# A change to a kernel

A Trainium2 kernel in Tile for eight cores. Each change is traced through the code before it is run; then its result is given, and at the end why.

## The inputs

From the reference program:

~~~python
D_MODEL = 1024
BATCH = 1
SEQ = 256
DEPTH = 2
N_MIXERS = 4
RMS_EPS = 1e-6
HEAD_DIM = 64
N_BUCKETS = 32
MAX_DISTANCE = 1024
N_BIAS_HEADS = D_MODEL // HEAD_DIM
POOL_WINDOWS = (2, 4, 8, 16)
N_POOL_GROUPS = len(POOL_WINDOWS)
POOL_GROUP = D_MODEL // N_POOL_GROUPS
DIL_PAIRS = ((128, 1), (512, 4), (2048, 16))
DIL_HEADS = D_MODEL // HEAD_DIM
DIFF_HEADS = D_MODEL // (2 * HEAD_DIM)
Q_BLOCK = 128
GQA_Q_HEADS = D_MODEL // HEAD_DIM
GQA_KV_HEADS = 4
GQA_WINDOW = 128
D_FF = 7 * D_MODEL // 2
N_EXPERTS = 8
TOP_K = 2
kernel_name = "hybrid_interleaved_encoder"
_drawn_inputs = setup_float32
def setup_float32(seed: int = 0) -> dict:
    key = jax.random.key(0)
    ks = jax.random.split(key, 24)
    f32 = jnp.float32
    def nrm(k, shape, scale):
        return jax.random.normal(k, shape, f32) * scale
    n_a = len(range(0, DEPTH, N_MIXERS))
    n_b = len(range(1, DEPTH, N_MIXERS))
    n_c = len(range(2, DEPTH, N_MIXERS))
    n_d = len(range(3, DEPTH, N_MIXERS))
    n_f = len(range(0, DEPTH, 2))
    n_m = len(range(1, DEPTH, 2))
    D = D_MODEL
    n_dil = len(DIL_PAIRS)
    gqa_cols = (GQA_Q_HEADS + 2 * GQA_KV_HEADS) * HEAD_DIM
    return {
        "x": nrm(ks[0], (BATCH, SEQ, D), 1.0),
        "rel_bias": nrm(ks[1], (N_BUCKETS, N_BIAS_HEADS), 0.5),
        "norm_mix": 1.0 + nrm(ks[2], (DEPTH, D), 0.1),
        "norm_ffn": 1.0 + nrm(ks[3], (DEPTH, D), 0.1),
        "norm_final": 1.0 + nrm(ks[4], (D,), 0.1),
        "a_w_in": nrm(ks[5], (n_a, D, D), D ** -0.5),
        "a_w_group": nrm(ks[6], (n_a, N_POOL_GROUPS, POOL_GROUP, POOL_GROUP), POOL_GROUP ** -0.5),
        "a_scale": 1.0 + nrm(ks[7], (n_a, D), 0.1),
        "a_w_out": nrm(ks[8], (n_a, D, D), D ** -0.5),
        "b_w_in": nrm(ks[9], (n_b, D, n_dil * 3 * DIL_HEADS * HEAD_DIM), D ** -0.5),
        "b_w_out": nrm(ks[10], (n_b, DIL_HEADS * HEAD_DIM, D), (DIL_HEADS * HEAD_DIM) ** -0.5),
        "c_w_in": nrm(ks[11], (n_c, D, 3 * D), D ** -0.5),
        "c_lambda": nrm(ks[12], (n_c, 4, HEAD_DIM), 0.1),
        "c_subln": 1.0 + nrm(ks[13], (n_c, 2 * HEAD_DIM), 0.1),
        "c_w_out": nrm(ks[14], (n_c, D, D), D ** -0.5),
        "d_w_in": nrm(ks[15], (n_d, D, gqa_cols), D ** -0.5),
        "d_sink": nrm(ks[16], (n_d, GQA_Q_HEADS), 1.0),
        "d_w_out": nrm(ks[17], (n_d, GQA_Q_HEADS * HEAD_DIM, D), (GQA_Q_HEADS * HEAD_DIM) ** -0.5),
        "f_w_gate_up": nrm(ks[18], (n_f, D, 2 * D_FF), D ** -0.5),
        "f_w_down": nrm(ks[19], (n_f, D_FF, D), D_FF ** -0.5),
        "m_router": nrm(ks[20], (n_m, D, N_EXPERTS), D ** -0.5),
        "m_w_gate_up": nrm(ks[21], (n_m, N_EXPERTS, D, 2 * D_FF), D ** -0.5),
        "m_w_down": nrm(ks[22], (n_m, N_EXPERTS, D_FF, D), D_FF ** -0.5),
    }
def setup_float32(seed=0):
    import zlib
    import numpy as np
    out = dict(_drawn_inputs(seed))
    spreads = {}
    factors = {}
    for name, (base, spread) in spreads.items():
        noise = np.random.default_rng([zlib.crc32(name.encode()), seed]).standard_normal(out[name].shape)
        drawn = base * np.exp(spread * noise) if base else spread * noise
        out[name] = __import__('jax').numpy.asarray(drawn.astype(out[name].dtype))
    for name, factor in factors.items():
        out[name] = (out[name] * factor).astype(out[name].dtype)
    return out
def setup_inputs():
    return {k: jnp.asarray(v).astype(jnp.bfloat16) for k, v in setup_float32(0).items()}
~~~

## The kernel

This version passes the check below.

~~~python
import math
import numpy as np
import ml_dtypes
import concourse.bass as bass
from concourse import mybir
BF = mybir.dt.bfloat16
F32 = mybir.dt.float32
ALU = mybir.AluOpType
ACT = mybir.ActivationFunctionType
AX = mybir.AxisListType
GROUPS = [list(range(8))]
EPS = 1e-6
NS = 96
NEG = -1e30
def input_shard_spec():
    ax = ("core_a", "core_b", "hbm")
    return {
        "a_w_in": (None, None, ax),
        "a_w_group": (None, ("core_a", "core_b"), "hbm", None),
        "a_scale": (None, ("core_a", "core_b")),
        "a_w_out": (None, ("core_a", "core_b"), None),
        "b_w_out": (None, ax, None),
        "f_w_down": (None, ax, None),
        "m_w_gate_up": (None, ax, None, None),
        "m_w_down": (None, ax, None, None),
        "rel_bias": (None, ax),
    }
def _tok_of_pos():
    pos = np.arange(256)
    a, b, i = pos // 64, (pos // 16) % 4, pos % 16
    return 16 * i + 4 * b + a
def _bucket(rel):
    half, max_exact = 16, 8
    n = np.abs(rel)
    big = max_exact + (
        np.log(np.maximum(n, 1).astype(np.float32) / np.float32(max_exact))
        / np.float32(math.log(1024 / max_exact)) * np.float32(half - max_exact)
    ).astype(np.int32)
    big = np.minimum(big, half - 1)
    return np.where(rel > 0, half, 0) + np.where(n < max_exact, n, big)
def _constants():
    bf = ml_dtypes.bfloat16
    tok = _tok_of_pos()
    c = {}
    pm = np.zeros((8, 128, 2, 256), np.float32)
    for core in range(8):
        w = (2, 4, 8, 16)[core // 2]
        for pos in range(256):
            s = tok[pos]
            lo, hi = max(s - w // 2, 0), min(s + w - w // 2, 256)
            col = np.zeros(256, np.float32)
            col[lo:hi] = 1.0 / (hi - lo)
            col[s] -= 1.0
            pm[core, :, :, pos] = 32 * col.reshape(2, 128).T
    c["pm"] = pm.astype(bf)
    mask = np.zeros((128, 2, 512), np.float32)
    for t in range(2):
        q = np.arange(128) + 128 * t
        k = np.arange(256)
        kt = np.arange(128) + 128 * t
        mask[:, t, 0:256] = np.where(np.abs(tok[k][None] - tok[q][:, None]) <= 64, 0, NEG)
        mask[:, t, 256:384] = np.where(kt[None] // 64 == q[:, None] // 64, 0, NEG)
        mask[:, t, 384:512] = np.where(kt[None] // 16 == q[:, None] // 16, 0, NEG)
    c["mask"] = mask.astype(bf)
    oh = np.zeros((32, 512), np.float32)
    m = np.arange(511)
    oh[_bucket(m - 255), m] = 1.0
    c["oh"] = oh.astype(bf)
    perm = np.zeros((256, 256), np.float32)
    perm[255 - tok, np.arange(256)] = 1.0
    c["perm"] = perm.reshape(2, 128, 256).transpose(1, 0, 2).astype(bf)
    idx = np.arange(128)
    pack = np.zeros((128, 448), np.float32)
    pack[:, 0:128] = np.eye(128)
    pack[:, 128:256] = idx[:, None] < idx[None]
    pack[:, 256:384] = (idx[:, None] % 16 == idx[None] % 16) / 1024.0
    for p in range(128):
        pack[p, 384 + p % 16] = 1.0
        pack[p, 416 + 16 + p % 16] = 1.0
    c["pack"] = pack.astype(bf)
    return c
def kernel(tc, ins, outs):
    nc = tc.nc
    out = outs[0]
    consts = {k: nc.inline_tensor(v, name="k_" + k) for k, v in _constants().items()}
    scratch = nc.dram_tensor("hankel", [2, 512], BF)
    from contextlib import ExitStack
    with ExitStack() as es:
        cpool = es.enter_context(tc.sbuf_pool(name="cpool", bufs=1))
        gu = es.enter_context(tc.sbuf_pool(name="gu", bufs=1))
        xp = es.enter_context(tc.sbuf_pool(name="xp", bufs=1))
        wk = es.enter_context(tc.sbuf_pool(name="wk", bufs=2))
        ps = es.enter_context(tc.psum_pool(name="ps", bufs=5))
        nm = es.enter_context(tc.psum_pool(name="nm", bufs=1))
        recv = [xp.tile([128, 1024], BF, name=f"recv{t}") for t in range(2)]
        hall = [xp.tile([128, 8, 128], BF, name=f"hall{t}") for t in range(2)]
        hN = [xp.tile([128, 8, 128], BF, name=f"hN{t}") for t in range(2)]
        gcol = xp.tile([128, 2], F32, name="gcol")
        shared = [t[:] for t in (*recv, *hall, *hN, gcol)]
        def load(shape, dt, src, name, pool, eng=None):
            t = pool.tile(shape, dt, name=name)
            (eng or nc.sync).dma_start(out=t[:], in_=src)
            return t
        queue, spare = [], [0.0]
        DEP = mybir.DependencyInfo(mybir.DependencyClass.Sync, mybir.DependencyReason.DATA)
        def stream(dst, src, us):
            queue.append((dst, src, us))
        def release(us, after=None):
            us += spare[0]
            while queue and queue[0][2] <= us:
                dst, src, t = queue.pop(0)
                d = nc.sync.dma_start(out=dst, in_=src)
                if after is not None:
                    tc.add_manual_dep(d.ins, after.ins.name, DEP, reason="window")
                    after = None
                us -= t
            spare[0] = min(us, 0.8)
        ET = mybir.EngineType
        with (tc.collective(replica_groups=GROUPS, shared_outs=shared, sems=17) as cc,
              tc.manual_schedule(engines={ET.PE, ET.Activation, ET.DVE, ET.Pool, ET.SP})):
            early1, early2 = ExitStack(), ExitStack()
            ep = early1.enter_context(tc.sbuf_pool(name="ep", bufs=1))
            e2 = early2.enter_context(tc.sbuf_pool(name="e2", bufs=1, side="right"))
            ones = cpool.tile([128, 128], BF, name="ones")
            nc.vector.memset(ones[:], 1.0)
            half = cpool.tile([128, 2], F32, name="half")
            nc.vector.memset(half[:], -0.5)
            tab = cpool.tile([128, 2], F32, name="tab")
            nc.scalar.activation(out=tab[:], in_=half[:], func=ACT.Exp)
            xs = ep.tile([128, 2, 1024], BF, name="xs")
            nc.sync.dma_start(out=xs[:, 0, :], in_=ins["x"][0, 0:128, :])
            nc.sync.dma_start(out=xs[:, 1, :], in_=ins["x"][0, 128:256, :])
            pack = load([128, 448], BF, consts["pack"][:], "pack", cpool)
            idb, lt, sel = pack[:, 0:128], pack[:, 128:256], pack[:, 384:448].rearrange("p (h m) -> p h m", h=2)
            small = ep.tile([10, 128], BF, name="small")
            nc.scalar.dma_start(out=small[0:8, :], in_=ins["norm_mix"][0].rearrange("(k p) -> k p", p=128))
            nc.scalar.dma_start(out=small[8:10, :], in_=ins["a_scale"][0].rearrange("(k p) -> k p", p=128))
            rb = load([32, 2], BF, ins["rel_bias"][:, :], "rb", ep, nc.scalar)
            oh = load([32, 512], BF, consts["oh"][:], "oh", ep, nc.scalar)
            pid = nc.sync.partition_id()
            pm = load([128, 2, 256], BF, consts["pm"][bass.ds(pid, 1)][0], "pm", ep)
            win = load([128, 8, 128], BF, ins["a_w_in"][0].rearrange("(k p) c -> p k c", p=128), "win", ep)
            perm = load([128, 2, 256], BF, consts["perm"][:], "perm", ep)
            wgr = load([128, 256], BF, ins["a_w_group"][0, 0], "wgr", ep)
            wao = ep.tile([128, 2, 1024], BF, name="wao")
            for o in range(2):
                nc.sync.dma_start(out=wao[:, o, :], in_=ins["a_w_out"][0, o * 128:(o + 1) * 128, :])
            xob = ep.tile([128, 2, 128], BF, name="xob")
            xr = ins["x"][0].rearrange("(p b t s) (j f) -> t b s j p f", p=16, b=4, t=2, s=2, j=8)
            core_b = pid % 4
            core_a = pid // 4
            for t in range(2):
                nc.sync.dma_start(out=xob[:, t, :], in_=xr[t][bass.ds(core_b, 1), bass.ds(core_a, 1)][0, 0])
            gn = []
            for i, v in enumerate((ins["norm_ffn"][0], ins["norm_mix"][1], ins["norm_ffn"][1], ins["norm_final"][:])):
                t = cpool.tile([128, 128], BF, name=f"gn{i}")
                nc.sync.dma_start(out=t[:], in_=v.rearrange("(j f) -> j f", j=8).unsqueeze(1).to_broadcast([8, 16, 128]))
                gn.append(t)
            mask = load([128, 2, 512], BF, consts["mask"][:], "mask", ep)
            fgu = ep.tile([128, 8, 2, 448], BF, name="fgu")
            fsrc = ins["f_w_gate_up"][0].rearrange("(k p) f -> p k f", p=128)
            for k in range(0, 8, 2):
                for h in range(2):
                    stream(fgu[:, k:k + 2, h, :], fsrc[:, k:k + 2, bass.ds(pid * 448 + 3584 * h, 448)], 0.695)
            fdn = ep.tile([112, 4, 1024], BF, name="fdn")
            for o in range(4):
                stream(fdn[:, o, :], ins["f_w_down"][0, o * 112:(o + 1) * 112, :], 0.695)
            wrb = ep.tile([128, 8, 8], BF, name="wrb")
            stream(wrb[:], ins["m_router"][0].rearrange("(k p) e -> p k e", p=128), 0.45)
            wqkv = e2.tile([128, 8, 9, 128], BF, name="wqkv")
            bsrc = ins["b_w_in"][0].rearrange("(k p) (s f) -> p k s f", p=128, s=9)
            for g in range(3):
                for k in range(0, 8):
                    stream(wqkv[:, k, 3 * g:3 * g + 3], bsrc[:, k, 3 * g:3 * g + 3, bass.ds(pid * 128, 128)], 0.55)
            wbo = e2.tile([128, 1024], BF, name="wbo")
            stream(wbo[:], ins["b_w_out"][0], 0.78)
            wgu = []
            msrc = ins["m_w_gate_up"][0, 0].rearrange("(k p) f -> p k f", p=128)
            def load_gu(c, pool):
                wgu.append([pool.tile([128, 8, 512], BF, name=f"wgu{c}_{h}", tag=f"wgu{c}_{h}") for h in range(2)])
                for h in range(2):
                    for k in range(0, 8, 2):
                        stream(wgu[c][h][:, k:k + 2, :], msrc[:, k:k + 2, h * 3584 + c * 512: h * 3584 + (c + 1) * 512], 0.794)
            for c in range(5):
                load_gu(c, gu)
            dsrc = ins["m_w_down"][0, 0].rearrange("(f p) d -> p f d", p=128)
            wdn = []
            def load_wdn(pool, tile=None):
                i = len(wdn)
                q, f = i // 14, 2 * (i % 14)
                t = pool.tile([128, 2, 512], BF, name=f"wdn{i}")[:] if tile is None else tile
                stream(t, dsrc[:, f:f + 2, q * 512:(q + 1) * 512], 0.794)
                wdn.append(t)
            release(3.6)
            first = cpool.tile([32, 1], F32, name="first")
            nc.vector.memset(first[:], 0.0)
            nc.vector.memset(first[0:16, :], 1.0)
            second = cpool.tile([32, 1], F32, name="second")
            nc.vector.tensor_scalar(out=second[:], in0=first[:], scalar1=-1.0, scalar2=1.0, op0=ALU.mult, op1=ALU.add)
            iota = cpool.tile([128, 128], BF, name="iota")
            nc.gpsimd.iota(iota[:], pattern=[[1, 128]], base=0, channel_multiplier=0, allow_small_or_imprecise_dtypes=True)
            used = [0]
            last = {}
            def send(dst, src, **kw):
                i = used[0]
                used[0] += 1
                inc = cc.remote_dma_broadcast_einops(dst, src, remote_sem=cc.sems[i], **kw)
                return lambda: cc.wait_inc(cc.sems[i], inc, acquire=[dst])
            def rs_send(t, stage):
                return send(recv[t][:], stage[:], rearrange="R (S p) f -> S (R p) f")
            bank_a = [nm.tile([128, 4, 128], F32, name=f"bank_a{t}") for t in range(2)]
            bank_b = nm.tile([128, 2, 128], F32, name="bank_b")
            warm_ps = bank_b[:, 0]
            def warm(n):
                for _ in range(n):
                    nc.tensor.matmul(warm_ps, lhsT=ones[:], rhs=ones[:], start=True, stop=True)
            def begin_sum(t, prev, ident, name):
                acc = bank_a[t][:, 0]
                nc.tensor.matmul(acc[:], lhsT=ident, rhs=prev, start=True, stop=False)
                return acc
            def add_parts(acc, piece, jjs):
                for i, jj in enumerate(jjs):
                    for h in range(2):
                        nc.tensor.matmul(acc[32 * jj:32 * jj + 32, :], lhsT=sel[:, h, :], rhs=piece(jj, h),
                                         start=False, stop=(h == 1), tile_position=(0, 32 * jj))
            def stats(t, acc, g, name):
                n = f"{name}{t}"
                sq = wk.tile([128, 128], BF, tag="sq", bufs=1, name="sq_" + n)
                ss = wk.tile([128, 1], F32, tag="ss", name="ss_" + n)
                nc.scalar.activation(out=sq[:], in_=acc[:], func=ACT.Square, accum_out=ss[:])
                xg = wk.tile([128, 128], F32, tag="xg", name="xg_" + n)
                nc.vector.tensor_tensor(out=xg[:], in0=acc[:], in1=g[:], op=ALU.mult)
                ms = bank_b[:, 1, t:t + 1]
                nc.tensor.matmul(ms[:], lhsT=blk[:], rhs=ss[:], start=True, stop=True)
                rs = wk.tile([128, 1], F32, tag="rs", name="rs_" + n)
                nc.vector.tensor_scalar(out=rs[:], in0=ms[:], scalar1=EPS, scalar2=None, op0=ALU.add)
                nc.gpsimd.tensor_tensor(out=rs[:], in0=rs[:], in1=half[:, 0:1], op=ALU.pow)
                xn = None
                if name != "d":
                    xn = wk.tile([128, 128], F32, tag=f"xn{t}", name="x_" + n)
                    nc.scalar.copy(out=xn[:], in_=acc[:])
                return rs, xg, xn
            def scaled(t, xg, rs, name):
                hn = wk.tile([128, 128], BF, tag="hn", name=f"hn_{name}{t}")
                nc.vector.tensor_scalar(out=hn[:], in0=xg[:], scalar1=rs[:], scalar2=None, op0=ALU.mult)
                return hn
            def ag_send(t, hn, name):
                tp = bank_a[t][:, 2]
                nc.tensor.matmul(tp[:], lhsT=hn[:], rhs=idb, start=True, stop=True)
                own = wk.tile([128, 128], BF, tag="own", name=f"own_{name}{t}")
                last["own"] = nc.vector.tensor_copy(out=own[:], in_=tp[:])
                return send(hall[t][:], own[:], repeat="R d f -> S d R f")
            def rows(t, hn, dst):
                return send(dst[t][:], hn[:], repeat="R (j p) f -> S (R p) j f", sizes={"j": 8})
            def tall_piece(t):
                return lambda jj, h: recv[t][:, (2 * jj + h) * 128:(2 * jj + h + 1) * 128]
            def hk_of(t, k):
                return hall[t][:, :, k * 16:(k + 1) * 16]
            warm(36)
            ssx = ep.tile([128, 2, 2], F32, name="ssx")
            junk = ep.tile([128, 2, 1024], BF, name="junk")
            for t in range(2):
                nc.scalar.activation(out=junk[:, t, 0:576], in_=xs[:, t, 0:576], func=ACT.Square, accum_out=ssx[:, 0, t:t + 1])
                nc.vector.scalar_tensor_tensor(out=junk[:, t, 576:], in0=xs[:, t, 576:], scalar=1.0, in1=xs[:, t, 576:],
                                               op0=ALU.mult, op1=ALU.mult, accum_out=ssx[:, 1, t:t + 1])
            rsx = ep.tile([128, 2], F32, name="rsx")
            nc.vector.scalar_tensor_tensor(out=rsx[:], in0=ssx[:, 0], scalar=1024 * EPS, in1=ssx[:, 1], op0=ALU.add, op1=ALU.add)
            nc.gpsimd.tensor_tensor(out=rsx[:], in0=rsx[:], in1=half[:], op=ALU.pow)
            sp = ps.tile([128, 10], BF, tag="ps", name="sp")
            nc.tensor.transpose(sp[:], small[:], idb[0:10, 0:10])
            smT = ep.tile([128, 10], F32, name="smT")
            nc.vector.tensor_copy(out=smT[:], in_=sp[:])
            vps = ps.tile([2, 512], F32, tag="ps", name="vps")
            nc.tensor.matmul(vps[:], lhsT=rb[:], rhs=oh[:], start=True, stop=True)
            vsb = ep.tile([2, 512], BF, name="vsb")
            nc.scalar.copy(out=vsb[:], in_=vps[:])
            nc.scalar.dma_start(out=scratch[:, :], in_=vsb[:])
            warm(6)
            blk = cpool.tile([128, 128], F32, name="blk")
            nc.vector.tensor_copy(out=blk[:], in_=pack[:, 256:384])
            idf = cpool.tile([128, 128], F32, name="idf")
            nc.vector.tensor_copy(out=idf[:], in_=idb)
            pms = ep.tile([128, 2, 256], BF, name="pms")
            for t in range(2):
                nc.vector.tensor_scalar(out=pms[:, t, :], in0=pm[:, t, :], scalar1=rsx[:, t:t + 1], scalar2=None, op0=ALU.mult)
            zT = ep.tile([128, 8, 256], BF, name="zT")
            for k in range(8):
                zp = ps.tile([128, 256], F32, tag="ps", name=f"zp{k}")
                for t in range(2):
                    nc.tensor.matmul(zp[:], lhsT=xs[:, t, k * 128:(k + 1) * 128], rhs=pms[:, t, :], start=(t == 0), stop=(t == 1))
                if k % 2 == 0:
                    nc.vector.tensor_scalar(out=zT[:, k, :], in0=zp[:], scalar1=smT[:, k:k + 1], scalar2=None, op0=ALU.mult)
                else:
                    nc.scalar.mul(out=zT[:, k, :], in_=zp[:], mul=smT[:, k:k + 1])
            mixT = ep.tile([128, 256], BF, name="mixT")
            mp = [ps.tile([128, 128], F32, tag="ps", name=f"mp{t}") for t in range(2)]
            for k in range(8):
                for t in range(2):
                    nc.tensor.matmul(mp[t][:], lhsT=win[:, k, :], rhs=zT[:, k, t * 128:(t + 1) * 128], start=(k == 0), stop=(k == 7))
            nc.vector.tensor_copy(out=mixT[:, 0:128], in_=mp[0][:])
            nc.scalar.copy(out=mixT[:, 128:256], in_=mp[1][:])
            yT = ep.tile([128, 2, 256], BF, name="yT")
            for o in range(2):
                yp = ps.tile([128, 256], F32, tag="ps", name=f"yp{o}")
                nc.tensor.matmul(yp[:], lhsT=wgr[:, o * 128:(o + 1) * 128], rhs=mixT[:], start=True, stop=True)
                if o == 0:
                    nc.vector.tensor_scalar(out=yT[:, o, :], in0=yp[:], scalar1=smT[:, 8 + o:9 + o], scalar2=None, op0=ALU.mult)
                else:
                    nc.scalar.mul(out=yT[:, o, :], in_=yp[:], mul=smT[:, 8 + o:9 + o])
            def project(t, name, lhs, rhs, scale=None, between=None):
                stage = wk.tile([128, 1024], BF, tag="stage", name=f"stage{name}{t}")
                for n in range(2):
                    pp = ps.tile([128, 512], F32, tag="ps", name=f"pp{name}{t}{n}")
                    for o, (l, r) in enumerate(zip(lhs, rhs)):
                        nc.tensor.matmul(pp[:], lhsT=l, rhs=r[:, n * 512:(n + 1) * 512], start=(o == 0), stop=(o == len(lhs) - 1))
                    if n == 0 and between:
                        between()
                    if n == 0:
                        if scale is None:
                            nc.vector.tensor_copy(out=stage[:, 0:512], in_=pp[:])
                        else:
                            nc.vector.tensor_scalar(out=stage[:, 0:512], in0=pp[:], scalar1=scale, scalar2=None, op0=ALU.mult)
                    elif scale is None:
                        last["stage"] = nc.scalar.copy(out=stage[:, 512:1024], in_=pp[:])
                    else:
                        last["stage"] = nc.scalar.mul(out=stage[:, 512:1024], in_=pp[:], mul=scale)
                return rs_send(t, stage)
            wait_rs = [project(t, "a", [yT[:, o, t * 128:(t + 1) * 128] for o in range(2)], [wao[:, o, :] for o in range(2)])
                       for t in range(2)]
            hk = ep.tile([128, 2, 2, 256], BF, name="hk")
            for h in range(2):
                for jt in range(2):
                    base = scratch[h:h + 1, jt * 128: jt * 128 + 256]
                    src = bass.AP(tensor=base.tensor, offset=base.offset, ap=[[1, 128], [1, 256]])
                    nc.scalar.dma_start(out=hk[:, jt, h, :], in_=src)
            bias = [[e2.tile([128, 512], BF, name=f"bias{h}{t}") for t in range(2)] for h in range(2)]
            bps = {}
            def bias_mm(h):
                for t in range(2):
                    bp = bps[h, t] = ps.tile([128, 256], F32, tag="ps", name=f"bp{h}{t}")
                    for jt in range(2):
                        hv = hk[:, jt, h, :].rearrange("j (i b a) -> j a b i", i=16, b=4, a=4)
                        nc.tensor.matmul(bp[:], lhsT=perm[:, jt, t * 128:(t + 1) * 128], rhs=hv, start=(jt == 0), stop=(jt == 1))
            def bias_add(h):
                for t in range(2):
                    bp = bps[h, t]
                    nc.vector.tensor_tensor(out=bias[h][t][:, 0:256], in0=bp[:], in1=mask[:, t, 0:256], op=ALU.add)
                    own = bp[:, t * 128:(t + 1) * 128].unsqueeze(1).to_broadcast([128, 2, 128])
                    nc.vector.tensor_tensor(out=bias[h][t][:, 256:512].rearrange("p (g k) -> p g k", g=2), in0=own,
                                            in1=mask[:, t, 256:512].rearrange("p (g k) -> p g k", g=2), op=ALU.add)
            warm(8)
            x1, wait_ag = [None] * 2, [None] * 2
            acc_a = [begin_sum(t, xob[:, t, :], idb, "a") for t in range(2)]
            rs_a, xg_a, hn = [None] * 2, [None] * 2, [None] * 2
            wait_rs[0]()
            add_parts(acc_a[0], tall_piece(0), range(4))
            rs_a[0], xg_a[0], x1[0] = stats(0, acc_a[0], gn[0], "a")
            release(2.4, last["stage"])
            wait_rs[1]()
            add_parts(acc_a[1], tall_piece(1), range(4))
            hn[0] = scaled(0, xg_a[0], rs_a[0], "a")
            rs_a[1], xg_a[1], x1[1] = stats(1, acc_a[1], gn[0], "a")
            wait_ag[0] = ag_send(0, hn[0], "a")
            hn[1] = scaled(1, xg_a[1], rs_a[1], "a")
            bias_mm(0)
            wait_ag[1] = ag_send(1, hn[1], "a")
            release(11.0, last["own"])
            bias_add(0)
            bias_mm(1)
            bias_add(1)
            wr = cpool.tile([128, 8, 8], F32, name="wr")
            hT = [ep.tile([112, 4, 128], BF, name=f"hT{t}") for t in range(2)]
            def gate_up(t, pr):
                bk = ps.tile([112, 2, 2, 128], F32, tag="ps", name=f"fgu{t}{pr}")
                for i in range(2):
                    ft = pr * 2 + i
                    for hh in range(2):
                        for k in range(8):
                            nc.tensor.matmul(bk[:, hh, i, :], lhsT=fgu[:, k, hh, ft * 112:(ft + 1) * 112], rhs=hk_of(t, k),
                                             start=(k == 0), stop=(k == 7))
                th = wk.tile([112, 2, 128], F32, tag="th", bufs=1, name=f"th{t}{pr}")
                nc.scalar.activation(out=th[:], in_=bk[:, 0], func=ACT.Tanh, scale=0.5)
                sg = wk.tile([112, 2, 128], F32, tag="sg", bufs=1, name=f"sg{t}{pr}")
                nc.vector.scalar_tensor_tensor(out=sg[:], in0=th[:], scalar=1.0, in1=bk[:, 0], op0=ALU.add, op1=ALU.mult)
                nc.vector.tensor_tensor(out=hT[t][:, pr * 2:pr * 2 + 2, :], in0=sg[:], in1=bk[:, 1], op=ALU.mult)
            def ffn_down(t, between=None):
                return project(t, "b", [hT[t][:, o, :] for o in range(4)], [fdn[:, o, :] for o in range(4)], scale=0.5,
                               between=between)
            x2 = [None] * 2
            acc_b, hn_b = [None] * 2, [None] * 2
            def sum_b(t):
                acc_b[t] = begin_sum(t, x1[t][:], idf[:], "b")
                wait_rs[t]()
                add_parts(acc_b[t], tall_piece(t), range(4))
                rs, xg, x2[t] = stats(t, acc_b[t], gn[1], "b")
                hn_b[t] = scaled(t, xg, rs, "b")
            def out_b(t):
                wait_ag[t] = ag_send(t, hn_b[t], "b")
                if t == 0:
                    release(1.2, last["own"])
            warm(8)
            wait_ag[0]()
            gate_up(0, 0)
            gate_up(0, 1)
            wait_ag[1]()
            gate_up(1, 0)
            wait_rs[0] = ffn_down(0)
            release(4.0, last["stage"])
            gate_up(1, 1)
            sum_b(0)
            warm(6)
            wait_rs[1] = ffn_down(1, between=lambda: (warm(10), out_b(0)))
            nc.vector.tensor_copy(out=wr[:], in_=wrb[:])
            release(4.0, last["stage"])
            warm(10)
            early1.close()
            m1 = es.enter_context(tc.sbuf_pool(name="m1", bufs=1, reuse_waits="tile"))
            for c in (5, 6):
                load_gu(c, m1)
            for i in range(10):
                load_wdn(m1)
            qk = [e2.tile([128, 3, 2, 128], BF, name=f"qk{t}") for t in range(2)]
            vv = [e2.tile([128, 3, 128], BF, name=f"vv{t}") for t in range(2)]
            hsb = [None] * 2
            at = {}
            def qkv_begin(t):
                wait_ag[t]()
                hsb[t] = e2.tile([128, 8, 128], BF, name=f"hs{t}", tag="hs", bufs=1)
                nc.gpsimd.tensor_copy(out=hsb[t][:].rearrange("d k (r p) -> d k r p", r=8),
                                      in_=hall[t][:].rearrange("d r (k p) -> d k r p", k=8))
            def qk_group(t, g):
                for s in range(2):
                    qp = ps.tile([128, 128], F32, tag="ps", name=f"qp{t}{g}{s}")
                    for k in range(8):
                        nc.tensor.matmul(qp[:], lhsT=wqkv[:, k, g * 3 + s, :], rhs=hk_of(t, k), start=(k == 0), stop=(k == 7))
                    if s == 0:
                        nc.scalar.mul(out=qk[t][:, g, 0, :], in_=qp[:], mul=0.125)
                    else:
                        nc.vector.tensor_copy(out=qk[t][:, g, 1, :], in_=qp[:])
            def v_all(t, k0=0, k1=8):
                if k0 == 0:
                    at["v", t] = ps.tile([128, 3, 128], F32, tag="ps", name=f"vp{t}")
                vp = at["v", t]
                for k in range(k0, k1):
                    nc.tensor.matmul(vp[:], lhsT=hsb[t][:, k, :], rhs=wqkv[:, k, 2::3, :], start=(k == 0), stop=(k == 7))
                if k1 == 8:
                    nc.scalar.copy(out=vv[t][:], in_=vp[:])
            qkv_begin(0)
            qk_group(0, 0)
            sum_b(1)
            assert len(queue) <= 75, len(queue)
            qk_group(0, 1)
            out_b(1)
            release(15.0, last["own"])
            qk_group(0, 2)
            v_all(0)
            qkv_begin(1)
            for g in range(3):
                qk_group(1, g)
            def logits(t, h):
                hs = slice(h * 64, h * 64 + 64)
                S = ps.tile([128, 512], F32, tag="ps", name=f"S{t}{h}")
                nc.tensor.matmul(S[:], lhsT=idb, rhs=bias[h][t][:], start=True, stop=False)
                q = qk[t][hs, :, 0, :]
                nc.tensor.matmul(S[:, 0:128], lhsT=q[:, 0], rhs=qk[0][hs, 0, 1, :], start=False, stop=False)
                nc.tensor.matmul(S[:, 128:256], lhsT=q[:, 0], rhs=qk[1][hs, 0, 1, :], start=False, stop=False)
                nc.tensor.matmul(S[:, 256:384], lhsT=q[:, 1], rhs=qk[t][hs, 1, 1, :], start=False, stop=False)
                nc.tensor.matmul(S[:, 384:512], lhsT=q[:, 2], rhs=qk[t][hs, 2, 1, :], start=False, stop=True)
                nmx = wk.tile([128, 1], F32, tag="nmx", name=f"nmx{t}{h}")
                nc.vector.tensor_reduce(out=nmx[:], in_=S[:], axis=AX.X, op=ALU.max, negate=True)
                P = e2.tile([128, 512], BF, tag="P", bufs=4, name=f"P{t}{h}")
                Z = wk.tile([128, 1], F32, tag="Z", bufs=4, name=f"Z{t}{h}")
                nc.scalar.activation(out=P[:], in_=S[:], func=ACT.Exp, bias=nmx[:], scale=1.0, accum_out=Z[:])
                at[t, h] = [P, Z]
            def flip(t, h):
                P, Z = at[t, h]
                rz = wk.tile([128, 1], F32, tag="rz", name=f"rz{t}{h}")
                nc.vector.reciprocal(rz[:], Z[:])
                dg = e2.tile([128, 128], BF, tag="dg", bufs=4, name=f"dg{t}{h}")
                nc.vector.tensor_scalar(out=dg[:], in0=idb, scalar1=rz[:], scalar2=None, op0=ALU.mult)
                at[t, h] = [P, dg]
            def flip_mm(t, h):
                P, dg = at[t, h]
                PTp = ps.tile([128, 4, 128], F32, tag="ps", name=f"PTp{t}{h}")
                for b in range(4):
                    nc.tensor.matmul(PTp[:, b, :], lhsT=P[:, b * 128:(b + 1) * 128], rhs=dg[:], start=True, stop=True)
                at[t, h] = PTp
            def flip_copy(t, h):
                PTp = at[t, h]
                PT = e2.tile([128, 4, 128], BF, tag="PT", bufs=2, name=f"PT{t}{h}")
                if h == 1:
                    nc.vector.tensor_copy(out=PT[:], in_=PTp[:])
                else:
                    nc.scalar.copy(out=PT[:], in_=PTp[:])
                at[t, h] = PT
            def values(t, h, op):
                hs = slice(h * 64, h * 64 + 64)
                PT = at[t, h]
                for b, (kt, g) in enumerate(((0, 0), (1, 0), (t, 1), (t, 2))):
                    nc.tensor.matmul(op[hs, :], lhsT=vv[kt][:, g, hs], rhs=PT[:, b, :], start=(b == 0), stop=(b == 3),
                                     tile_position=(0, h * 64))
            def attn_out(t, op):
                oT = e2.tile([128, 128], BF, tag="oT", bufs=2, name=f"oT{t}")
                nc.vector.tensor_copy(out=oT[:], in_=op[:])
                wait_rs[t] = project(t, "c", [oT[:]], [wbo])
            op = [bank_a[t][:, 1] for t in range(2)]
            logits(0, 0)
            logits(0, 1)
            v_all(1, 0, 4)
            logits(1, 0)
            flip(0, 0)
            logits(1, 1)
            flip(0, 1)
            v_all(1, 4, 8)
            flip_mm(0, 0)
            flip_copy(0, 0)
            flip_mm(0, 1)
            flip(1, 0)
            flip_copy(0, 1)
            values(0, 0, op[0])
            flip_mm(1, 0)
            flip_copy(1, 0)
            flip(1, 1)
            values(0, 1, op[0])
            flip_mm(1, 1)
            attn_out(0, op[0])
            release(1.6, last["stage"])
            flip_copy(1, 1)
            values(1, 0, op[1])
            values(1, 1, op[1])
            attn_out(1, op[1])
            release(2.4, last["stage"])
            x3, wait_h = [None] * 2, [None] * 2
            rsc = wk.tile([32, 1], F32, tag="rsc", name="rsc", bufs=1)
            acc_c = [begin_sum(t, x2[t][:], idf[:], "c") for t in range(2)]
            rs_c, xg_c = [None] * 2, [None] * 2
            rtp = [None] * 2
            hfT = wk.tile([128, 8, 2, 16], F32, tag="hfT", name="hfT", bufs=1)
            def rotate(t):
                rtp[t] = ps.tile([128, 128], F32, tag="ps", name=f"rtp{t}")
                nc.tensor.transpose(rtp[t][:], xg_c[t][:], idf[:])
            def rotate_copy(t):
                nc.scalar.copy(out=hfT[:, :, t, :], in_=rtp[t][:].rearrange("d (j p) -> d j p", j=8))
            warm(10)
            wait_rs[0]()
            add_parts(acc_c[0], tall_piece(0), range(4))
            rs_c[0], xg_c[0], x3[0] = stats(0, acc_c[0], gn[2], "c")
            rotate(0)
            rotate_copy(0)
            wait_rs[1]()
            add_parts(acc_c[1], tall_piece(1), range(4))
            hn3 = scaled(0, xg_c[0], rs_c[0], "c")
            wait_h[0] = rows(0, hn3, hN)
            rs_c[1], xg_c[1], x3[1] = stats(1, acc_c[1], gn[2], "c")
            rotate(1)
            rotate_copy(1)
            hn3 = scaled(1, xg_c[1], rs_c[1], "c")
            wait_h[1] = rows(1, hn3, hN)
            last["hn"] = nc.vector.tensor_copy(out=rsc[:], in_=rs_c[0][0:32, :])
            nc.vector.tensor_tensor(out=rsc[:], in0=rsc[:], in1=first[:], op=ALU.mult)
            nc.vector.scalar_tensor_tensor(out=rsc[:], in0=second[:], scalar=rs_c[1][0:32, :], in1=rsc[:], op0=ALU.mult, op1=ALU.add)
            release(2.4, last["hn"])
            early2.close()
            lp = es.enter_context(tc.sbuf_pool(name="lp", bufs=1, side="right", reuse_waits="tile"))
            for i in range(18):
                load_wdn(lp)
            lg = ps.tile([32, 8], F32, tag="ps", name="lg")
            for k in range(8):
                nc.tensor.matmul(lg[:], lhsT=hfT[:, k].rearrange("d t p -> d (t p)"), rhs=wr[:, k, :], start=(k == 0), stop=(k == 7))
            mx = wk.tile([32, 8], F32, tag="mx", name="mx")
            nc.vector.max(out=mx[:], in_=lg[:])
            nm0 = wk.tile([32, 1], F32, tag="nm0", name="nm0")
            nc.vector.tensor_scalar(out=nm0[:], in0=mx[:, 0:1], scalar1=rsc[:], scalar2=-1.0, op0=ALU.mult, op1=ALU.mult)
            E = wk.tile([32, 8], F32, tag="E", name="E")
            nc.scalar.activation(out=E[:], in_=lg[:], func=ACT.Exp, bias=nm0[:], scale=rsc[:])
            gt = wk.tile([32, 8], F32, tag="gt", name="gt")
            den = wk.tile([32, 1], F32, tag="den", name="den")
            nc.vector.scalar_tensor_tensor(out=gt[:], in0=lg[:], scalar=mx[:, 1:2], in1=E[:], op0=ALU.is_ge, op1=ALU.mult,
                                           accum_out=den[:])
            rden = wk.tile([32, 1], F32, tag="rden", name="rden")
            nc.vector.reciprocal(rden[:], den[:])
            last["gt"] = nc.vector.tensor_scalar(out=gt[:], in0=gt[:], scalar1=rden[:], scalar2=None, op0=ALU.mult)
            wait_g = send(gcol[:], gt[:], rearrange="R (t p) S -> S (R p) t", sizes={"t": 2})
            release(1e9, last["gt"])
            wait_h[0]()
            wait_h[1]()
            wait_g()
            mk = lp.tile([128, 2], BF, name="mk")
            nc.vector.tensor_scalar(out=mk[:], in0=gcol[:], scalar1=0.0, scalar2=None, op0=ALU.is_gt)
            mkf = lp.tile([128, 2], F32, name="mkf")
            nc.vector.tensor_scalar(out=mkf[:], in0=gcol[:], scalar1=0.0, scalar2=None, op0=ALU.is_gt)
            rk = ps.tile([128, 3], F32, tag="ps", name="rk")
            nc.tensor.matmul(rk[:, 0:1], lhsT=lt, rhs=mk[:, 0:1], start=True, stop=True)
            nc.tensor.matmul(rk[:, 1:2], lhsT=lt, rhs=mk[:, 1:2], start=True, stop=False)
            nc.tensor.matmul(rk[:, 1:2], lhsT=ones[:], rhs=mk[:, 0:1], start=False, stop=True)
            for t in range(2):
                nc.tensor.matmul(rk[:, 2:3], lhsT=ones[:], rhs=mk[:, t:t + 1], start=(t == 0), stop=(t == 1))
            rks = lp.tile([128, 3], F32, name="rks")
            nc.vector.tensor_copy(out=rks[:], in_=rk[:])
            hid = lp.tile([128, 28, NS], BF, name="hid")
            oh_b = lp.tile([128, 2, NS], BF, name="ohb")
            hg = lp.tile([128, 8, NS], BF, name="hg")
            def pick(base, name):
                rank = rks
                if base:
                    rank = wk.tile([128, 3], F32, tag="rank", name="rank" + name, bufs=1)
                    nc.vector.tensor_scalar(out=rank[:], in0=rks[:], scalar1=-float(base), scalar2=None, op0=ALU.add)
                for t in range(2):
                    nc.vector.tensor_scalar(out=oh_b[:, t], in0=iota[:, 0:NS], scalar1=rank[:, t:t + 1], scalar2=mkf[:, t:t + 1],
                                            op0=ALU.is_equal, op1=ALU.mult)
                for q in range(2):
                    gp = ps.tile([128, 4, NS], F32, tag="ps", name=f"hgp{name}{q}")
                    for i in range(4):
                        for t in range(2):
                            nc.tensor.matmul(gp[:, i, :], lhsT=hN[t][:, q * 4 + i, :], rhs=oh_b[:, t, :], start=(t == 0), stop=(t == 1))
                    if q == 0:
                        nc.vector.tensor_copy(out=hg[:, 0:4], in_=gp[:])
                    else:
                        nc.scalar.copy(out=hg[:, 4:8], in_=gp[:])
            def slot_f32(name):
                oh_f = wk.tile([128, 2, NS], F32, tag="ohf", name="ohf" + name, bufs=1)
                nc.vector.tensor_copy(out=oh_f[:], in_=oh_b[:])
                return oh_f
            def slot_tables(name, ohT, gsl, oh_f):
                gs = ps.tile([NS, 1], F32, tag="ps", name="gs" + name)
                for t in range(2):
                    nc.tensor.matmul(gs[:], lhsT=oh_f[:, t, :], rhs=gcol[:, t:t + 1], start=(t == 0), stop=(t == 1))
                nc.vector.tensor_scalar(out=gsl[:], in0=gs[:], scalar1=0.5, scalar2=None, op0=ALU.mult)
                otp = ps.tile([NS, 2, 128], BF, tag="ps", name="otp" + name)
                for t in range(2):
                    nc.tensor.transpose(otp[:, t, :], oh_b[:, t, :], idb)
                nc.vector.tensor_copy(out=ohT[:], in_=otp[:])
            def expert_up(c, name, dst):
                bk = []
                for h in range(2):
                    b = ps.tile([128, 4, NS], F32, tag="ps", name=f"m{name}{c}{h}")
                    for i in range(4):
                        for k in range(8):
                            nc.tensor.matmul(b[:, i, :], lhsT=wgu[c][h][:, k, i * 128:(i + 1) * 128], rhs=hg[:, k, :],
                                             start=(k == 0), stop=(k == 7))
                    bk.append(b)
                th = wk.tile([128, 4, NS], F32, tag="th", name=f"mth{name}{c}", bufs=1)
                nc.scalar.activation(out=th[:], in_=bk[0][:], func=ACT.Tanh, scale=0.5)
                sg = wk.tile([128, 4, NS], F32, tag="sg", name=f"msg{name}{c}", bufs=1)
                nc.vector.scalar_tensor_tensor(out=sg[:], in0=th[:], scalar=1.0, in1=bk[0][:], op0=ALU.add, op1=ALU.mult)
                nc.vector.tensor_tensor(out=dst, in0=sg[:], in1=bk[1][:], op=ALU.mult)
            gsl = lp.tile([NS, 1], F32, name="gsl")
            ohT = lp.tile([NS, 2, 128], BF, name="ohT")
            extra = [hall[t][:].rearrange("p j f -> p (j f)") for t in range(2)]
            pick(0, "")
            ohf0 = slot_f32("")
            cnt = lp.tile([1, 1], mybir.dt.int32, name="cnt")
            nc.vector.tensor_copy(out=cnt[:], in_=rks[0:1, 2:3])
            for c in range(7):
                expert_up(c, "", hid[:, c * 4:c * 4 + 4, :])
                if c == 0:
                    slot_tables("", ohT, gsl, ohf0)
                    for t in range(2):
                        nc.gpsimd.memset(extra[t], 0.0)
                    count = nc.values_load(cnt[0:1, 0:1], min_val=0, max_val=256,
                                           engines=[ET.PE, ET.Activation, ET.DVE])
            with tc.If(count > NS):
                for n in range(1, -(-256 // NS)):
                    pick(n * NS, f"x{n}")
                    gslx = lp.tile([NS, 1], F32, name=f"gslx{n}", tag="gslx")
                    ohTx = lp.tile([NS, 2, 128], BF, name=f"ohTx{n}", tag="ohTx")
                    slot_tables(f"x{n}", ohTx, gslx, slot_f32(f"x{n}"))
                    ypx = [bank_a[q][:].rearrange("p a b -> p (a b)") for q in range(2)]
                    for c in range(7):
                        hx = wk.tile([128, 4, NS], BF, tag="hx", name=f"hx{n}{c}", bufs=1)
                        expert_up(c, f"x{n}", hx[:])
                        for i in range(4):
                            f = c * 4 + i
                            for q in range(2):
                                nc.tensor.matmul(ypx[q][0:NS, :], lhsT=hx[:, i, :], rhs=wdn[q * 14 + f // 2][:, f % 2, :],
                                                 start=(f == 0), stop=(f == 27))
                    for q in range(2):
                        y = lp.tile([NS, 512], BF, name=f"yx{n}{q}", tag="y", bufs=1)
                        nc.vector.tensor_scalar(out=y[:], in0=ypx[q][0:NS, :], scalar1=gslx[:], scalar2=None, op0=ALU.mult)
                        for t in range(2):
                            pp = ps.tile([128, 512], F32, tag="ps", name=f"px{n}{q}{t}")
                            nc.tensor.matmul(pp[:], lhsT=ohTx[:, t, :], rhs=y[:], start=True, stop=True)
                            dst = extra[t][:, q * 512:(q + 1) * 512]
                            nc.vector.tensor_tensor(out=dst, in0=pp[:], in1=dst, op=ALU.add)
            def down(q, f0, f1, yp):
                for f in range(f0, f1):
                    for i in range(2):
                        nc.tensor.matmul(yp[i][:], lhsT=hid[:, f, :], rhs=wdn[q * 14 + f // 2][:, f % 2, i * 256:(i + 1) * 256],
                                         start=(f == 0), stop=(f == 27))
            def scatter(q, yp):
                y = lp.tile([NS, 512], BF, name=f"y{q}", tag="y", bufs=1)
                nc.vector.tensor_scalar(out=y[:, 0:256], in0=yp[0][:], scalar1=gsl[:], scalar2=None, op0=ALU.mult)
                nc.scalar.mul(out=y[:, 256:512], in_=yp[1][:], mul=gsl[:])
                stage = wk.tile([128, 2, 512], BF, tag="stage", name=f"stageD{q}")
                for t in range(2):
                    pp = ps.tile([128, 512], F32, tag="ps", name=f"pd{q}{t}")
                    nc.tensor.matmul(pp[:], lhsT=idb, rhs=extra[t][:, q * 512:(q + 1) * 512], start=True, stop=False)
                    nc.tensor.matmul(pp[:], lhsT=ohT[:, t, :], rhs=y[:], start=False, stop=True)
                    if t == 0:
                        nc.vector.tensor_copy(out=stage[:, t], in_=pp[:])
                    else:
                        nc.scalar.copy(out=stage[:, t], in_=pp[:])
                return send(recv[q][:].rearrange("p (t f) -> p t f", t=2), stage[:], rearrange="R (S p) t f -> S (R p) t f")
            yp = [[ps.tile([NS, 256], F32, tag="ps", name=f"yp0{i}") for i in range(2)]]
            down(0, 0, 28, yp[0])
            yp.append([ps.tile([NS, 256], F32, tag="ps", name=f"yp1{i}") for i in range(2)])
            down(1, 0, 4, yp[1])
            w0 = scatter(0, yp[0])
            down(1, 4, 28, yp[1])
            accs = [begin_sum(t, x3[t][:], idf[:], "d") for t in range(2)]
            w1 = scatter(1, yp[1])
            def half_piece(q, t):
                return lambda jj, h: recv[q][:, t * 512 + (2 * (jj - 2 * q) + h) * 128: t * 512 + (2 * (jj - 2 * q) + h + 1) * 128]
            w0()
            for t in range(2):
                add_parts(accs[t], half_piece(0, t), (0, 1))
            w1()
            wf = [None] * 2
            for t in range(2):
                add_parts(accs[t], half_piece(1, t), (2, 3))
                rs, xg, _ = stats(t, accs[t], gn[3], "d")
                yo = scaled(t, xg, rs, "d")
                wf[t] = rows(t, yo, hall)
            orr = out[0].rearrange("(p b t s) f -> t s b p f", p=16, b=4, t=2, s=2)
            for t in range(2):
                wf[t]()
                for s in range(2):
                    (nc.sync if s == 0 else nc.scalar).dma_start(out=orr[t, s], in_=hall[t][s * 64:(s + 1) * 64].rearrange("p j f -> p (j f)"))
~~~

## The check

Each version is built for the chip and then run in the instruction-level simulator with its race detector on. The run must end, and the outputs must be finite and agree with the reference within bounds. A version can fail by a data race, a semaphore race, a deadlock, NaN or inf, wrong values, a read of memory that it has not written, or a refusal by the build. The simulator fills memory that was never written with NaN and refuses most reads of bytes that still belong to an earlier tile. Tile gives a tile its slot at its first write; tiles of one tag take their slots in the order in which the code first writes them, while other ready work may be reordered; a deadlock over slots is found when the kernel is built.

## Change 1, to the kernel above

~~~diff
--- before.py
+++ after.py
@@ -10,7 +10,7 @@
 AX = mybir.AxisListType
 GROUPS = [list(range(8))]
 EPS = 1e-6
-NS = 96
+NS = 88
 NEG = -1e30
 def input_shard_spec():
     ax = ("core_a", "core_b", "hbm")
@@ -123,6 +123,8 @@
             e2 = early2.enter_context(tc.sbuf_pool(name="e2", bufs=1, side="right"))
             ones = cpool.tile([128, 128], BF, name="ones")
             nc.vector.memset(ones[:], 1.0)
+            zero = cpool.tile([128, 128], BF, name="zero")
+            nc.vector.memset(zero[:], 0.0)
             half = cpool.tile([128, 2], F32, name="half")
             nc.vector.memset(half[:], -0.5)
             tab = cpool.tile([128, 2], F32, name="tab")
@@ -659,6 +661,50 @@
                         nc.gpsimd.memset(extra[t], 0.0)
                     count = nc.values_load(cnt[0:1, 0:1], min_val=0, max_val=256,
                                            engines=[ET.PE, ET.Activation, ET.DVE])
+            def down_begin(q):
+                yp = [ps.tile([128, 2, NS], F32, tag="ps", name=f"yp{q}{i}") for i in range(2)]
+                for i in range(2):
+                    nc.tensor.matmul(yp[i][:].rearrange("d b n -> d (b n)"), lhsT=zero[:], rhs=hid[:, 0:2, :].rearrange("p b n -> p (b n)"),
+                                     start=True, stop=False)
+                return yp
+            def down(q, f0, f1, yp):
+                for f in range(f0, f1):
+                    for b in range(4):
+                        nc.tensor.matmul(yp[b // 2][:, b % 2, :], lhsT=wdn[q * 14 + f // 2][:, f % 2, b * 128:(b + 1) * 128],
+                                         rhs=hid[:, f, :], start=False, stop=(f == 27 and b % 2 == 1))
+            def turn(q, yp):
+                yt = lp.tile([128, 4, NS], BF, name=f"yt{q}", tag="yt", bufs=1)
+                nc.vector.tensor_copy(out=yt[:, 0:2], in_=yp[0][:])
+                nc.scalar.copy(out=yt[:, 2:4], in_=yp[1][:])
+                return yt
+            def turn_mm(q, yt):
+                yn = [ps.tile([NS, 2, 128], F32, tag="ps", name=f"yn{q}{i}") for i in range(2)]
+                for b in range(4):
+                    nc.tensor.matmul(yn[b // 2][:, b % 2, :], lhsT=yt[:, b, :], rhs=idb, start=True, stop=True)
+                y = lp.tile([NS, 512], BF, name=f"y{q}", tag="y", bufs=1)
+                nc.vector.tensor_scalar(out=y[:, 0:256], in0=yn[0][:].rearrange("n b d -> n (b d)"), scalar1=gsl[:], scalar2=None, op0=ALU.mult)
+                nc.scalar.mul(out=y[:, 256:512], in_=yn[1][:].rearrange("n b d -> n (b d)"), mul=gsl[:])
+                return y
+            def scatter(q, y):
+                stage = wk.tile([128, 2, 512], BF, tag="stage", name=f"stageD{q}")
+                pps = []
+                for t in range(2):
+                    if q == 0:
+                        pp = bank_a[t][:].rearrange("p a b -> p (a b)")
+                    else:
+                        pp = ps.tile([128, 512], F32, tag="ps", name=f"pd{q}{t}")[:]
+                    nc.tensor.matmul(pp, lhsT=idb, rhs=extra[t][:, q * 512:(q + 1) * 512], start=True, stop=False)
+                    pps.append(pp)
+                for t in range(2):
+                    nc.tensor.matmul(pps[t], lhsT=ohT[:, t, :], rhs=y[:], start=False, stop=True)
+                    if t == 0:
+                        nc.vector.tensor_copy(out=stage[:, t], in_=pps[t])
+                    else:
+                        nc.scalar.copy(out=stage[:, t], in_=pps[t])
+                return send(recv[q][:].rearrange("p (t f) -> p t f", t=2), stage[:], rearrange="R (S p) t f -> S (R p) t f")
+            yp0 = down_begin(0)
+            down(0, 0, 28, yp0)
+            t0 = turn(0, yp0)
             with tc.If(count > NS):
                 for n in range(1, -(-256 // NS)):
                     pick(n * NS, f"x{n}")
@@ -682,33 +728,15 @@
                             nc.tensor.matmul(pp[:], lhsT=ohTx[:, t, :], rhs=y[:], start=True, stop=True)
                             dst = extra[t][:, q * 512:(q + 1) * 512]
                             nc.vector.tensor_tensor(out=dst, in0=pp[:], in1=dst, op=ALU.add)
-            def down(q, f0, f1, yp):
-                for f in range(f0, f1):
-                    for i in range(2):
-                        nc.tensor.matmul(yp[i][:], lhsT=hid[:, f, :], rhs=wdn[q * 14 + f // 2][:, f % 2, i * 256:(i + 1) * 256],
-                                         start=(f == 0), stop=(f == 27))
-            def scatter(q, yp):
-                y = lp.tile([NS, 512], BF, name=f"y{q}", tag="y", bufs=1)
-                nc.vector.tensor_scalar(out=y[:, 0:256], in0=yp[0][:], scalar1=gsl[:], scalar2=None, op0=ALU.mult)
-                nc.scalar.mul(out=y[:, 256:512], in_=yp[1][:], mul=gsl[:])
-                stage = wk.tile([128, 2, 512], BF, tag="stage", name=f"stageD{q}")
-                for t in range(2):
-                    pp = ps.tile([128, 512], F32, tag="ps", name=f"pd{q}{t}")
-                    nc.tensor.matmul(pp[:], lhsT=idb, rhs=extra[t][:, q * 512:(q + 1) * 512], start=True, stop=False)
-                    nc.tensor.matmul(pp[:], lhsT=ohT[:, t, :], rhs=y[:], start=False, stop=True)
-                    if t == 0:
-                        nc.vector.tensor_copy(out=stage[:, t], in_=pp[:])
-                    else:
-                        nc.scalar.copy(out=stage[:, t], in_=pp[:])
-                return send(recv[q][:].rearrange("p (t f) -> p t f", t=2), stage[:], rearrange="R (S p) t f -> S (R p) t f")
-            yp = [[ps.tile([NS, 256], F32, tag="ps", name=f"yp0{i}") for i in range(2)]]
-            down(0, 0, 28, yp[0])
-            yp.append([ps.tile([NS, 256], F32, tag="ps", name=f"yp1{i}") for i in range(2)])
-            down(1, 0, 4, yp[1])
-            w0 = scatter(0, yp[0])
-            down(1, 4, 28, yp[1])
+            yp1 = down_begin(1)
+            down(1, 0, 4, yp1)
+            y0 = turn_mm(0, t0)
+            down(1, 4, 10, yp1)
+            w0 = scatter(0, y0)
+            down(1, 10, 28, yp1)
+            t1 = turn(1, yp1)
             accs = [begin_sum(t, x3[t][:], idf[:], "d") for t in range(2)]
-            w1 = scatter(1, yp[1])
+            w1 = scatter(1, turn_mm(1, t1))
             def half_piece(q, t):
                 return lambda jj, h: recv[q][:, t * 512 + (2 * (jj - 2 * q) + h) * 128: t * 512 + (2 * (jj - 2 * q) + h + 1) * 128]
             w0()
~~~

### Trace

1. The hunks in order.
 - `NS` goes from 96 to 88. This touches `hid`, `oh_b`, `hg`, `gsl`, `ohT`, `hx`, `th`/`sg`, `ohf` and the `If` threshold.
 - `zero` is a new [128,128] BF tile in `cpool`, set by a DVE memset.
 - `down_begin`, `down`, `turn`, `turn_mm` and `scatter` are defined before `tc.If`. They use tag "ps", new tag "yt" in `lp`, tag "y", `bank_a[t]` and `stage`.
 - The q=0 down projection and `turn(0, yp0)` now run before the `If`.
 - The tail is reordered as `down_begin(1)`, `down(1,0,4)`, `turn_mm(0)`, `down(1,4,10)`, `scatter(0)`, `down(1,10,28)`, `turn(1)`, `begin_sum`, `scatter(1)`.

2. Does 88 still cover every token? `range(1, -(-256 // NS))` gives -(-256//88) = 3, so n = 1, 2. The slots cover ranks 0–87, 88–175 and 176–263, and at most 256 are needed. A count of 89 to 96, which did not branch before, now enters the `If`. There `pick` subtracts 88 or 176 from `rks`, and `iota[:, 0:NS]` matches 0..87. `ypx[q][0:NS, :]` holds 88 partitions and starts at f=0 with `start=True`. The n=2 trip selects nothing and adds zero. Both paths give the same sum.

3. Are shapes with 88 legal? `gp` and the `expert_up` bank are 4*88*4 = 1408 bytes, inside one 2 KiB bank. `otp` is [88,2,128] BF; each transpose writes 128 elements per row, even and 4-byte aligned, so the two-element word rule for narrow transposes holds. The K=88 matmuls contract `ohT[:, t, :]` [88,128] with `y` [88,512]; all start at partition 0.

4. Space is tight, so it is added up per partition, with slots rounded to 32 bytes.
 - `cpool` 4096, including 256 for `zero`.
 - `gu` 81920.
 - `xp` 12320.
 - `wk` 14528, with `th` and `sg` 1408 each, `ohf` and `hx` 704 each.
 - `m1` 32768 + 20480 = 53248.
 - `lp` 36864 for 18 `wdn`, `hid` 4928, `oh_b` 352, `hg` 1408, `yt` 704, `y` 1024, two `ohT` tables 1024, small tiles 192, total 46496.
 
 The sum is 212608 against about 208 KiB. The change itself is +256 (`zero`), +704 (`yt`), -448 (`hid`), -32 (`oh_b`), -128 (`hg`), -128 and -128 (`th`, `sg`), -64 (`ohf`), -64 (`hx`): -32. Thus the total shrinks. In the early phase `cpool` plus `wk` is 128 smaller, which leaves `ep` and `e2` more room.

5. Is the accumulation in `down` seeded correctly? `yp` is [128,2,88] F32, 704 bytes. `down_begin` multiplies `zero` by `hid[:, 0:2, :]`, [128,176], with `start=True`. That clears the bank's bits, writes 0 to all 176 columns and sets their bits. `hid` was written for all 28 f by seven `expert_up` calls and `zero` by `nc.vector.memset(zero[:], 0.0)`, so no NaN enters.
 
 At f=0, b=0 the write goes to `yp[0][:,0,:]` with `start=False` and adds to zero; b=1 goes to columns 88–175; b=2,3 go to the other tile. At f=13 the operand is `wdn[6][:, 1, ...]`; at f=27 it is `wdn[13][:, 1, ...]`, and for q=1 `wdn[27]`, the last of 28. No second `start=True` hits either bank while the groups are open, so neither half loses its partial sum.
 
 The b%2==0 half never gets `stop=True`. The Trainium skill's PSUM page says the last flag has no observable effect, and `logits` is also read after a stop on its last columns only. The values are complete.

6. Is the orientation right? The result is sum over f of wdn[f,d]*hid[f,n], laid out [d,n]. `turn` copies blocks 0–1 on DVE and 2–3 on ACT into `yt[:, b, :]`. `turn_mm` computes `yt[:, b, :]`.T @ `idb`, so block b gives [88 n,128 d] in `yn[b // 2][:, b % 2, :]`. Flattening (b d) gives columns 0–255 and 256–511, matching `y`. Each of those four matmuls starts and stops by itself; the second `start=True` in a bank clears bits, not data, and nothing accumulates afterwards. One extra BF rounding of y is small. `gsl` still supplies the 0.5 and the gate.

7. Do the five "ps" slots deadlock? `yp0` takes two, freed by the copies in `turn(0)` before the `If`. Inside the `If` none of them is live. Afterwards `yp1` holds two and `yn0` two, four in all; `yn0` is freed by the two scalings into `y`. `scatter(0)` takes none from `ps`. Then `turn(1)` frees `yp1`, `yn1` takes two, and `pd1` takes two with both opened first. The `yn1` readers stand before `pd1` in the code, so at most four are live. No wait points backward.

8. Do the one-slot tags "yt" and "y" collide? `t0` is written before the `If` and read by `turn_mm(0)`; the `If` body never names "yt". `t1` is first written after that read. In the `If` "y" is used by `yx`; then `y0` is written in `turn_mm(0)` and last read in `scatter(0)`, and `y1` is written in `turn_mm(1)`, later. Each reuse follows its reader in program order.

9. Does the `If` spoil anything live across it? It overwrites `hg`, `oh_b` and `extra`, plus `bank_a` through `ypx`. `hid` is complete and untouched; `gsl` and `ohT` were made at c==0. `extra` is read only in `scatter`, after the `If`. `count` is loaded for PE, Activation and DVE before the new work, and those are the engines of the body.

10. Is `bank_a` free in `scatter(0)`? The acc "c" column was read by `stats` before routing, and `ypx` by the scaling into `yx`. The matmul `pp` starts at column 0 with `start=True`, covers the 512 columns, and is copied to `stage` by DVE (t=0) and ACT (t=1). `begin_sum(t, ..., "d")` comes later in PE order and rewrites `bank_a[t][:, 0]`; Tile orders it behind the copies as a same-tile access. Those copies wait only for earlier PE work, so no cycle arises. `add_parts` then accumulates on the fresh sum with nothing else in the bank.

11. Are the remote writes still ordered? The send count is unchanged. `rows(t, yo, hall)` follows `w1()`, which needs every core's `stage` of q=1. That stage needs its matmuls reading `extra`, and the q=0 reads precede them on PE, where matmuls complete in order. So `hall` is no longer read when a peer overwrites it.

12. Nothing found survives. The riskiest new access is the whole-bank use of `bank_a[t]` in `scatter(0)` ahead of the final sums; `nc.vector.tensor_copy(out=stage[:, t], in_=pps[t])` and its ACT twin, placed before `begin_sum`, close it. The SBUF margin is thin but grows by 32 bytes. The forecast is a pass.

Verdict before the run: it passes the check (chance of passing: 85 in 100).

### Result

The version passed the check.

## Why change 1 passed

A near version deadlocked:

~~~text
concourse.bass_interp.DeadlockException: Deadlock detected!
Tile hgpx10_1927 (needed by I-1922, BassTileConditionalBlock from kernel.py::707) is waiting for a slot of tag 'ps' of pool 'ps' (bufs=5); only 2 of that tag's slots are held (by yp00_1806, yp01_1807), but this control-flow block can't start until as many are free as its body uses.
If the tiles on a line above must be live at the same time, raise bufs= for their tag or give some of them another tag.
Core 0, ins I-3149, InstMatmult from kernel.py::667 deadlocked waiting for instruction I-1922, BassTileConditionalBlock from kernel.py::707 to start in instruction I-3149
[cut]
~~~

From that version to this one:

~~~diff
--- before.py
+++ after.py
@@ -677,7 +677,7 @@
                 nc.vector.tensor_copy(out=yt[:, 0:2], in_=yp[0][:])
                 nc.scalar.copy(out=yt[:, 2:4], in_=yp[1][:])
+                return yt
+            def turn_mm(q, yt):
                 yn = [ps.tile([NS, 2, 128], F32, tag="ps", name=f"yn{q}{i}") for i in range(2)]
-                return yt, yn
-            def turn_mm(q, yt, yn):
                 for b in range(4):
                     nc.tensor.matmul(yn[b // 2][:, b % 2, :], lhsT=yt[:, b, :], rhs=idb, start=True, stop=True)
@@ -705,4 +705,5 @@
             yp0 = down_begin(0)
             down(0, 0, 28, yp0)
+            t0 = turn(0, yp0)
             with tc.If(count > NS):
                 for n in range(1, -(-256 // NS)):
@@ -729,7 +730,6 @@
                             nc.vector.tensor_tensor(out=dst, in0=pp[:], in1=dst, op=ALU.add)
             yp1 = down_begin(1)
-            t0 = turn(0, yp0)
             down(1, 0, 4, yp1)
-            y0 = turn_mm(0, *t0)
+            y0 = turn_mm(0, t0)
             down(1, 4, 10, yp1)
             w0 = scatter(0, y0)
@@ -737,5 +737,5 @@
             t1 = turn(1, yp1)
             accs = [begin_sum(t, x3[t][:], idf[:], "d") for t in range(2)]
-            w1 = scatter(1, turn_mm(1, *t1))
+            w1 = scatter(1, turn_mm(1, t1))
             def half_piece(q, t):
                 return lambda jj, h: recv[q][:, t * 512 + (2 * (jj - 2 * q) + h) * 128: t * 512 + (2 * (jj - 2 * q) + h + 1) * 128]
~~~

The weakest place is the boundary of `tc.If(count > NS)`. The q=0 projection now fills two tiles of tag "ps" (`bufs=5`) before a block whose body also draws on that tag. The line that keeps it right is `t0 = turn(0, yp0)`, placed before the `If`. Its two copies, on DVE and ACT, are the last reads of `yp0`, so both slots come free without anything that follows the block.

The near version had that call after the `If`. Its message says that yp00_1806 and yp01_1807 held two slots, and that block I-1922 could not start until as many were free as its body uses. Three were free, so the body's demand must be above three; the message gives no figure. The releasing copies stood behind the block on DVE and ACT, engines that the manual schedule lists, so likely neither could go first. I-3149, a matmul at line 667, is likely the opening matmul of `down_begin(1)`; it waits for the block too.

The deciding rule, that a block needs its body's slots free at entry, comes from the message. In the earlier passing kernel every `yp` tile came after the block, so none was held at its entry. Tile found this while building, so no program reaches a chip.

The trace in hindsight. Step 7 decided it: the `yp0` slots are "freed by the copies in `turn(0)` before the `If`", and "Inside the `If` none of them is live". It did not state the entry rule, but those facts satisfy it. Step 12 ranked `bank_a` riskiest, while the near run broke on the "ps" slots.

Step 10 is false in "Those copies wait only for earlier PE work": they write `stage`, a tag of `wk` with `bufs=2`, so `stageD0` must also await release of the `stagec0` slot by its send. No cycle follows. Step 9 is false in "`extra` is read only in `scatter`, after the `If`": the body's `nc.vector.tensor_tensor(out=dst, in0=pp[:], in1=dst, op=ALU.add)` reads `extra` too, harmlessly, since it adds to it in place on DVE. Step 11's conclusion holds, but its reason is incomplete: `w1()` only declares a coming count and holds no engine, and what holds `rows` back is that `yo` is computed from sums whose `add_parts` read `recv[1]`, the buffer that waits for that count. Recounting step 4 gives 212608 bytes and a change of -32, as stated.

The pass settles the slot order, the space and the values on this input. Whether the overflow arm ran is not shown.

To carry over. When work that fills tiles of a limited tag moves ahead of a `tc.If` whose body uses that tag, check that the last read of each such tile also stands before the block, and count the slots left free at its entry.
